# A change to a kernel

A Trainium2 kernel in raw Bass. Each change is traced through the code before it is run; then its result is given, and at the end why.

## The inputs

From the reference program:

~~~python
D_MODEL = 1024
BATCH = 1
SEQ = 256
DEPTH = 2
N_MIXERS = 2
N_META = 16
D_FF = 2816
CONV_WIDTH = 3
HEAD_DIM = 64
V_DIM = 2 * HEAD_DIM
N_HEADS = D_MODEL // (2 * HEAD_DIM)
ROT_DIM = HEAD_DIM // 4
ROPE_THETA = 500000.0
Q_BLOCK = 128
FRONT_PAD = Q_BLOCK - N_META
N_CONV_LAYERS = (DEPTH + N_MIXERS - 1) // N_MIXERS
N_ATTN_LAYERS = DEPTH // N_MIXERS
NORM_EPS = 1e-6
SUBLN_EPS = 1e-5
NEG_INF = -1e30
DEPTH_2 = 1
HEAD_DIM_2 = 128
DSA_HEADS = 4
MOBA_HEADS = 4
IDX_HEADS = 8
IDX_DIM = 64
DSA_TOPK_MAX = 256
MOBA_BLOCK = 256
MOBA_TOPK = 3
D_FF_2 = -(-8 * D_MODEL // 768) * 256
ROPE_THETA_2 = 10000.0
EPS = 1e-6
NEG = -1e30
DSA_Q_BLOCK = 128
MOBA_Q_BLOCK = 32
DSA_W = DSA_HEADS * HEAD_DIM_2
MOBA_W = MOBA_HEADS * HEAD_DIM_2
IN_SIZES = (DSA_W, DSA_W, DSA_W, IDX_HEADS * IDX_DIM, IDX_DIM, IDX_HEADS,
            MOBA_W, MOBA_W, MOBA_W, D_MODEL, D_MODEL)
IN_W = sum(IN_SIZES)
N_MOD = 6
_drawn_inputs = setup_inputs
def setup_inputs(seed=0):
    out = dict(first_inputs(seed))
    for name, value in second_inputs(seed + 1).items():
        if name != "x":
            out[name + "_2"] = value
    return out
def setup_inputs(seed=0):
    import zlib
    import numpy as np
    out = dict(_drawn_inputs(seed))
    spreads = {}
    factors = {'attn_subln_g': 4.648,
     'ln_ffn2': 3.121,
     'b_mod_2': 3.16,
     'g_mix_norm_2': 8.0,
     'g_ffn_norm_2': 6.875,
     'g_q_dsa_2': 8.0,
     'g_k_dsa_2': 8.0,
     'g_q_moba_2': 8.0,
     'g_k_moba_2': 8.0}
    for name, (base, spread) in spreads.items():
        noise = np.random.default_rng([zlib.crc32(name.encode()), seed]).standard_normal(out[name].shape)
        drawn = base * np.exp(spread * noise) if base else spread * noise
        out[name] = __import__('jax').numpy.asarray(drawn.astype(out[name].dtype))
    for name, factor in factors.items():
        out[name] = (out[name] * factor).astype(out[name].dtype)
    return out
~~~

## The kernel

This version passes the check below. Parts that the changes do not touch are left out, as marked.

~~~python
import math
from contextlib import ExitStack
import numpy as np
import concourse.bass as bass
from concourse import mybir
F32, F32R, BF16 = mybir.dt.float32, mybir.dt.float32r, mybir.dt.bfloat16
ACT = mybir.ActivationFunctionType
ALU = mybir.AluOpType
AX = mybir.AxisListType
P = 128
D = 1024
KT = D // P
SEQ, META = 256, 16
TOK = SEQ + META
# ... lines 15 to 50 left out
        self.name, self.units, self.tiles, self.T = name, units, tiles, tokens
        self.cols = SEQ + 2 if name == "gate_up" and plan["u"] > N_SHIFTED else tokens
        self.u0, self.t0 = plan["u"], plan["t"]
# ... lines 54 to 92 left out
    def bank(self, t):
        first = 2 * GROUP if self.name == "w_in" else GROUP
        return (t - self.t0) % 4 if self.quad and t >= self.t0 + first else (t + self.shift) % 8
def build(nc, w_units, mod_units, x_in, vectors, constants, tables2, out):
    ctx = ExitStack()
    with ctx:
# ... lines 99 to 103 left out
        stages = {}
# ... lines 105 to 139 left out
        H_UP4 = 6 * KT
# ... lines 141 to 161 left out
        qkv2 = {n: at(n, i * 4 * KB, [P, 4, SEQ]) for i, n in enumerate(("q_a", "k_a"))}
# ... lines 163 to 182 left out
        h = sb("h", [P, KT, TOK])
        mod = sb("mod", [P, 48])
        x_at = -(-nc.sbuf_base // 32) * 32
        x_bytes = KT * PITCH * 4
        sb("x_area", [P, (2 * x_bytes) // 4 - PITCH + TOK])
        x_hi = nc.alloc_sbuf_tensor_at("x_hi", [P, KT, PITCH], F32R, offset=x_at)
        x_lo = nc.alloc_sbuf_tensor_at("x_lo", [P, KT, PITCH], F32R, offset=x_at + x_bytes)
        f_at = -(-nc.sbuf_base // 32) * 32
        f = sb("f", [P, KT, TOK])
# ... lines 192 to 199 left out
        sq_sum = norm_part("sq_sum", 8 * TOK, [P, TOK])
        std_col = norm_part("std_col", 12 * TOK, [P, 4])
        r_col = norm_part("r_col", 12 * TOK + 32, [P, 4])
        rstd = norm_part("rstd", 12 * TOK + 64, [P, TOK])
# ... lines 204 to 211 left out
        silu_c = sb("silu_c", [P, KT])
        eps = sb("eps", [P, 4])
# ... lines 214 to 224 left out
        ones, ident, rot2, rot_i = (con[:, c * P:c * P + P] for c in range(4))
        rot1, cos1, sin1 = tab1[:, 0:P], tab1[:, P:P + TOK], tab1[:, P + TOK:P + 2 * TOK]
        ps = ctx.enter_context(nc.psum_tensor("ps", [P, 8, 512], F32))
# ... lines 228 to 233 left out
        S = {n: sem(n) for n in (
            "hi_ready", "lo_ready", "hi_piece", "lo_piece", "eps_ready", "lam_product", "warm_ready", "warmed", "weights_used", "tile_done", "tile_evicted",
            "x_hi_ready", "x_ready", "shift_ready", "act_in_ready", "a_hi_ready", "a_ready", "silu_done",
            "sq_ready", "sq_used", "sumsq_ready", "stats_done", "std_ready", "rstd_columns", "rstd_spread", "rstd_kept", "f_ready", "f_kept",
# ... lines 238 to 242 left out
            "rows_done", "row_sums", "row_scaled", "row_products", "row_roped", "rows_turned", "rows_stored",
# ... lines 244 to 246 left out
        class Count:
            def __init__(self):
                self.n = {}
            def up(self, name, k=1):
                self.n[name] = self.n.get(name, 0) + k
                return self.n[name]
            def now(self, name):
                return self.n.get(name, 0)
# ... lines 255 to 260 left out
        def side_bank(st):
            return (st.t0 + st.shift + 7) % 8
# ... lines 263 to 268 left out
        def _(sp):
# ... lines 270 to 300 left out
            sp.wait_ge(out_stored, 16 * KT)
        @block.gpsimd
        def _(gp):
# ... lines 304 to 307 left out
            for u in range(MOD_UNITS):
# ... lines 309 to 316 left out
                if u % MOD_PER == 0:
                    gp.wait_ge(S["x_ready"], X0["up", u // MOD_PER] + KT)
# ... lines 319 to 324 left out
        def _(pe):
# ... lines 326 to 355 left out
            def group(st, g, xs, i=0, x_base=None, bank_busy=None, between=None, halves=(0, 1)):
                for half in halves:
# ... lines 358 to 361 left out
                    for kk in range(4):
                        k = 4 * half + kk
                        hi_first = x_base is not None and k == 0 and st.u0 > 0
                        if hi_first:
                            pe.wait_ge(S["x_hi_ready"], x_base + 1)
                            for m in range(GROUP):
                                t = st.tile(g) + m
                                wait_bank(st, t, 8 * i)
                                if bank_busy is not None:
# ... lines 371 to 376 left out
                        if x_base is not None:
# ... lines 378 to 383 left out
                        for m in range(0 if not hi_first else GROUP, GROUP):
                            t = st.tile(g) + m
                            if k == 0:
                                wait_bank(st, t, 8 * i)
                                if bank_busy is not None:
                                    bank_busy(m)
                            ins = three_pass(ps[:, st.bank(t), 0:st.cols], u % RING, (kk * GROUP + m) * P,
                                             xs[0][:, k, 0:st.cols], xs[1][:, k, 0:st.cols], k == 0, k == KT - 1)
                            if k == KT - 1:
                                ins.then_inc(S["tile_done"], 1)
                        if between is not None:
                            for job in between.get(k, ()):
# ... lines 396 to 398 left out
            def paired(st, g, xs, bank_busy=None, between=None, halves=(0, 1)):
                for half in halves:
                    u = st.u0 + 2 * g + half + (1 if st.name == "w_in" else 0)
                    pe.wait_ge(S["lo_ready"], u + 1)
                    for n in range(8):
                        kk, pair = n % 4, n // 4
                        k = 4 * half + kk
                        for m in (2 * pair, 2 * pair + 1):
                            t = st.tile(g) + m
                            if k == 0:
                                wait_bank(st, t)
                                if bank_busy is not None:
                                    bank_busy(m)
                            ins = three_pass(ps[:, st.bank(t), 0:st.cols], u % RING, (kk * GROUP + m) * P,
                                             xs[0][:, k, 0:st.cols], xs[1][:, k, 0:st.cols], k == 0, k == KT - 1)
                            if k == KT - 1:
                                ins.then_inc(S["tile_done"], 1)
                        if n % 2 == 1 and between is not None:
                            for job in between.get(4 * half + n // 2, ()):
# ... lines 418 to 424 left out
                for m in tiles:
                    three_pass(ps[:, st.bank(st.t0 + m), 0:st.T], u % RING, (kk * 8 + m) * P,
                               xs[0][:, k, 0:st.T], xs[1][:, k, 0:st.T], k == 0, False)
            def k_outer(st, xs, a_base, done=(), done_units=0, busy=None):
                for n in range(st.units):
                    u = st.u0 + n
                    pe.wait_ge(S["lo_ready"], u + 1)
                    last = n == st.units - 1
                    order = [(kk, m) for kk in range(2) for m in range(8)]
                    if last:
                        order = [(kk, m) for m in range(8) for kk in range(2)]
                    if n < done_units:
                        order = [(kk, m) for kk, m in order if m not in done]
                    for kk, m in order:
                        k = 2 * n + kk
                        if m == 0:
                            pe.wait_ge(S["a_ready"], a_base + k + 1)
                        if k == 0:
                            wait_bank(st, st.t0 + m)
                            if busy is not None and m in busy:
                                busy[m]()
                        ins = three_pass(ps[:, st.bank(st.t0 + m), 0:st.T], u % RING, (kk * 8 + m) * P,
                                         xs[0][:, k, 0:st.T], xs[1][:, k, 0:st.T], k == 0, k == 2 * st.units - 1)
                        if k == 2 * st.units - 1:
                            ins.then_inc(S["tile_done"], 1)
                    if not last:
# ... lines 451 to 464 stand in the diff
                pe.wait_ge(S["sq_ready"], c.up("sq_ready", KT))
                for n, at_token in enumerate(starts(T)):
                    ins = pe.matmul(ps[:, bank + n, 0:1], sq[:, 1, at_token:at_token + P], ones[:, 0:1],
                                    start=False, stop=True)
                ins.then_inc(S["stats_done"], 1)
            def keep_busy(st, n):
                bank = st.bank(st.t0 + 3)
                for _ in range(n):
                    pe.matmul(ps[:, bank, 0:TOK], ident_b[:, :], mask[:, :], start=True, stop=True)
            def spread(T, bank):
                pe.wait_ge(S["rstd_columns"], c.up("rstd_columns"))
                for n, at_token in enumerate(starts(T)):
                    ins = pe.matmul(ps[:, bank, at_token:at_token + P], r_col[:, n:n + 1].broadcast_to([P, P]), ident,
                                    start=True, stop=True)
                ins.then_inc(S["rstd_spread"], 1)
            def stats(st, nx, evict=True, filler=8):
                if evict:
                    pe.wait_ge(S["f_ready"], c.up("f_ready", COPIED))
                column_sums_split(nx.T, st.bank(st.t0))
                keep_busy(st, 5)
                spread(nx.T, spread_bank(nx))
                keep_busy(st, filler)
            def mod_sums(part, bank, columns):
                pe.wait_ge(S["mod_used"], MOD_PER * (part + 1))
                for n in columns:
                    ins = pe.matmul(ps[:, bank, 288 + n:289 + n], mod_acc[part][:, n // 2, (n % 2) * P:(n % 2) * P + P],
                                    ones[:, 0:1], start=True, stop=True)
                if columns[-1] == 2 * MOD_PER - 1:
                    ins.then_inc(S["mod_psum"], 1)
            def wait_side(part, m=None):
# ... lines 495 to 507 stand in the diff
                            range(4 * (k - COPIED), 4 * (k - COPIED) + 4))
                        between[k] = [job] + between.get(k, [])
                if st.u0 == 0:
                    between = {6: [lambda: lambda_sums()]}
                bank_busy = None
                if st is stages["up", 4]:
# ... lines 514 to 520 stand in the diff
                    k, pair = n % 4, n // 4
                    for m in (2 * pair, 2 * pair + 1):
                        t = st.t0 + GROUP + m
                        if k == 0:
                            wait_bank(st, t)
# ... lines 526 to 534 stand in the diff
                ins.then_inc(S["weights_used"], 1)
                (paired if st.quad else group)(st, 1, (x_hi, x_lo), between=jobs, halves=(1,))
            def second_group_of_all():
                st = stages["up", 0]
                def product(m, k):
                    ins = three_pass(ps[:, st.bank(st.t0 + GROUP + m), 0:TOK], 2 + k // 4, (k % 4 * GROUP + m) * P,
                                     x_hi[:, k, 0:TOK], x_lo[:, k, 0:TOK], k == 0, k == KT - 1)
                    if k == KT - 1:
                        ins.then_inc(S["tile_done"], 1)
                    return ins
                for k in range(KT):
                    if k in (0, 6):
                        pe.wait_ge(S["lo_ready"], 3 + k // 6)
                    elif k == 4:
                        pe.wait_ge(S["lo_piece"], 5)
                    product(0, k)
# ... lines 551 to 564 stand in the diff
                        ins.then_inc(S["weights_used"], 1)
            def first_groups(st, x_base, part=None):
                group_0(st, x_base, part)
                if st.u0 == 0:
                    second_group_of_all()
                else:
                    second_group(st, part)
            def gate_up(n, x_base, part=None):
                st = stages["up", n]
                first_groups(st, x_base, part)
                with pe.Fori(0, 4) as i:
                    group(st, 2, (x_hi, x_lo), i)
                    group(st, 3, (x_hi, x_lo), i)
                group(st, 10, (x_hi, x_lo))
            pe.wait_ge(S["warm_ready"], 1)
            for n in range(WARM):
                ins = pe.matmul(ps[:, 0, 0:TOK], ident_b[:, :], mask[:, :], start=True, stop=True)
            ins.then_inc(S["warmed"], 1)
            gate_up(0, 0)
            k_outer(stages["down", 0], (a_hi, a_lo), A0["up", 0])
            conv = stages["conv_in"]
            stats(stages["down", 0], conv)
            first_groups(conv, X0["conv_in"], 0)
            with pe.Fori(0, 2) as i:
                group(conv, 2, (x_hi, x_lo), i)
                group(conv, 3, (x_hi, x_lo), i)
            k_outer(stages["conv_out"], (a_hi, a_lo), A0["conv_in"])
# ... lines 592 to 599 left out
            def bank7_free():
                for name, n in (("v_stored", c.now("turned")), ("rotation_read", c.now("rotated")),
                                ("head_std", c.now("head_sums")), ("act_in_ready", I0["qkv"] + c.now("head_spread"))):
                    if n:
                        pe.wait_ge(S[name], n)
            def turn(g, w):
                at_token = (0, META, META + P)[w]
                bank7_free()
                pe.wait_ge(S["tile_evicted"], qkv.evicted(qkv.t0 + GROUP * (V_GROUP[g] + 1)))
                for m in range(4):
                    ins = pe.transpose(ps[:, 7, m * P:(m + 1) * P], v1_T[:, m, at_token:at_token + P], ident)
                ins.then_inc(S["turned"], 1)
                c.up("turned")
            def rot(g, m, bank=7):
# ... lines 614 to 617 left out
                else:
                    pe.wait_ge(S["probs_ready"], 2 * c.now("scored"))
# ... lines 620 to 637 left out
            def turn_p(s):
# ... lines 639 to 641 left out
                for w, at_key in enumerate((0, META, META + P)[:s % 2 + 2]):
# ... lines 643 to 654 left out
            def head_sums(squares, bank, columns=range(8), last=7):
                for n in columns:
                    ins = pe.matmul(ps[:, bank, n:n + 1], squares[:, n // 2, (n % 2) * P:(n % 2) * P + P], ones[:, 0:1],
# ... lines 658 to 661 left out
            def head_spread(heads, banks):
                pe.wait_ge(S["head_columns"], c.now("head_sums"))
# ... lines 664 to 684 left out
            paired(qkv, 2, xs, between={
# ... lines 686 to 691 left out
            paired(qkv, 3, xs, between={
# ... lines 693 to 696 left out
            paired(qkv, 4, xs, between={
# ... lines 698 to 703 left out
            paired(qkv, 5, xs, between={
# ... lines 705 to 786 left out
            def small_group():
                u = w_in.u0
                pe.wait_ge(S["lo_ready"], u + 1)
                for k in range(KT):
                    pe.wait_ge(S["x_ready"], X0["w_in"] + k + 1)
                    for m in range(2):
                        if k == 0:
                            wait_bank(w_in, w_in.t0 + m)
                        ins = three_pass(ps[:, m, 0:SEQ], u % RING, (k * 2 + m) * P, x_hi[:, k, 0:SEQ],
                                         x_lo[:, k, 0:SEQ], k == 0, k == KT - 1)
                        if k == KT - 1:
# ... lines 798 to 800 left out
            def bank7_free():
                for name, n in (("v_stored", c.now("turned")), ("rotation_read", c.now("rotated")),
                                ("head_std", c.now("head_sums")), ("tab_stored", c.now("tab_turned")),
                                ("rows_stored", c.now("rows_turned")), ("o_evicted", c.now("pv_done"))):
# ... lines 805 to 821 left out
            def idx_scores(r):
# ... lines 823 to 827 left out
                for b, i in enumerate(heads):
# ... lines 829 to 849 left out
            def rows(j, between):
                for half in range(2):
# ... lines 852 to 856 left out
                    for n, (kk, qt) in enumerate(order):
# ... lines 858 to 871 left out
                        ins = pe.matmul(dst, xh, wl, start=False, stop=k == KT - 1)
                        if k == KT - 1:
                            ins.then_inc(S["rows_done"], 1)
                        if n % 2 == 1:
                            for job in between.get(4 * half + n // 2, ()):
# ... lines 877 to 879 left out
            def first_gates(between):
                u = w_in.u0 + 15
                pe.wait_ge(S["lo_ready"], u + 1)
                for n in range(8):
# ... lines 884 to 890 left out
                    if n % 2 == 1:
                        for job in between.get(n // 2, ()):
                            job()
                ins.then_inc(S["weights_used"], 1)
            def scores2(s):
# ... lines 896 to 898 left out
                bias = sel[:, qt, 0:n] if which == 1 else mask[:, TOK - P:TOK]
# ... lines 900 to 903 left out
                pe.wait_ge(S["probs_ready"], 2 * c.now("scored"))
                for comp in range(2):
# ... lines 906 to 908 left out
                    ins = pe.matmul(ps[:, 4 + comp, 0 if which == 1 else n - P:n], ident_b[:, :], bias,
# ... lines 910 to 912 left out
            def turn_p2(s):
                n = s % 2 + 1
                pe.wait_ge(S["weights_ready"], c.up("weights_ready"))
                pe.wait_ge(S["pT_ready"], c.now("p_turned"))
# ... lines 917 to 936 left out
            group(w_in, 0, xs, between={1: [lambda: key_and_weights()]})
# ... lines 938 to 952 left out
            paired(w_in, 7, xs, between={5: [lambda: turn_rows(3, 1)]}, halves=(1,))
            paired(w_in, 8, xs, between={
# ... lines 955 to 957 left out
            paired(w_in, 9, xs, between={
# ... lines 959 to 962 left out
            pe.wait_ge(S["probs_ready"], 2 * c.now("scored"))
            pe.wait_ge(S["pT_ready"], c.now("p_turned"))
# ... lines 965 to 971 left out
        def _(dve):
# ... lines 973 to 982 left out
            def split_to(u_end):
                while nxt[0] < min(u_end, n_units):
                    if quarters[0]:
                        low_piece(4 - quarters[0])
                    else:
                        low_part(nxt[0])
                        nxt[0] += 1
# ... lines 990 to 1004 left out
            def gated_eviction(n, g, i=0):
# ... lines 1006 to 1013 left out
                dve.tensor_tensor(gate, ps[:, b:b + 2, 0:C], bcast(rstd, C), ALU.mult).then_inc(S["tile_evicted"], 2)
                dve.wait_ge(S["tile_done"], t + 4 + 8 * i)
                dve.tensor_tensor(up, ps[:, b + 2:b + 4, 0:C], bcast(rstd, C), ALU.mult).then_inc(S["tile_evicted"], 2)
# ... lines 1017 to 1030 left out
            def gate_up(n, mod_work=iter(())):
                st = stages["up", n]
                for g in range(2):
                    split_to(st.u0 + 2 * g + 5)
                    gated_eviction(n, g)
                split_to(st.u0 + 9)
# ... lines 1037 to 1073 left out
            def down(n, mod_work=iter(())):
                st = stages["down", n]
                for n, u in enumerate(range(nxt[0], end_of(st) + 1)):
                    for _ in range((1, 1, 2, 1, 2, 1, 2, 1, 0)[n]):
                        next(mod_work, None)
                    split_to(u + 1)
            def add_square(m, T, last=7):
                if m == 0 or m > last:
                    return
                dve.wait_ge(S["sq_ready"], c.now("sq_ready") + m + 1)
                first = sq[:, 0, 0:T] if m == 1 else sq_sum[:, 0:T]
                if m > 1:
                    dve.wait_ge(S["sq_used"], c.now("sq_used") + m - 1)
                dve.tensor_tensor(sq_sum[:, 0:T], first, sq[:, m % 2, 0:T], ALU.add)\
# ... lines 1088 to 1091 left out
            def root(T, between=None):
                n = 2 if T == 2 * P else 3
                dve.wait_ge(S["std_ready"], c.up("std_ready"))
                dve.reciprocal(r_col[:, 0:n], std_col[:, 0:n]).then_inc(S["rstd_columns"], 1)
                if between is not None:
                    between()
                dve.wait_ge(S["rstd_spread"], c.up("rstd_spread"))
            def shift_columns(shift):
                dve.wait_ge(S["shift_ready"], 1)
                dve.tensor_tensor(x_lo[:, :, SEQ:SEQ + 2], shift.unsqueeze(2).broadcast_to([P, KT, 2]),
                                  x_hi[:, :, SEQ:SEQ + 2].bitcast(F32), ALU.subtract)
            def tail(st, gain, nx, next_gain, shift=None, normed=True):
                T = st.T
                off = TOK - T
                split_to(nx.u0 + (1 if st is stages["attn_out"] else 2))
                if normed:
                    for m in range(8):
                        add_square(m, T, last=6)
                        if m < COPIED:
                            dve.wait_ge(S["sq_ready"], c.now("sq_ready") + m + 1)
# ... lines 1112 to 1115 left out
                    dve.wait_ge(S["f_ready"], c.now("f_ready"))
                    root(T, between=lambda: low_piece(1))
                pieces = {2: lambda: low_piece(1), 4: lambda: low_piece(1)} if st is stages["attn_out"] else None
                update_and_prepare(T, off, gain, next_gain, shift, normed, nx, spread=ps[:, spread_bank(nx), :],
                                   src=None if normed else st, between=pieces)
# ... lines 1121 to 1124 left out
            def update_and_prepare(T, off, gain, next_gain, shift, normed, nx, update=True, spread=None, src=None, between=None):
                n_h = c.now("h_ready")
                n_v = c.now("vec_chain")
                deferred = shift is None
                last = 7 if deferred else 6
                hi, lo = x_hi, x_lo
                for m in range(8 + 2):
                    if update and m < 8 and normed:
# ... lines 1133 to 1136 left out
                        dve.tensor_tensor(pair_a[:, m % 2, 0:T], f[:, m, 0:T], spread[:, 0:T], ALU.mult)\
                           .then_inc(S["vec_chain"], 1)
                        c.up("vec_chain")
                    if m >= 2 and nx is not None:
# ... lines 1141 to 1154 left out
                                                 hi[:, k, 0:T].bitcast(F32), ALU.mult, ALU.subtract)\
                           .then_inc(S["x_ready"], 1)
                    if between is not None and m in between:
                        between[m]()
                if update:
                    c.up("h_ready", 8)
                if nx is None:
                    return
                squares_done(last)
                if deferred:
                    return
                low_piece(1)
                root(T, between=lambda: low_piece(1))
                for m in range(8 + 2):
                    if m < 8:
                        dve.tensor_tensor(f[:, m, 0:T], h[:, m, off:off + T], spread[:, 0:T], ALU.mult)\
                           .then_inc(S["vec_chain"], 1)
                        c.up("vec_chain")
                    k = m - 1
                    if 0 <= k < 8:
                        dve.wait_ge(S["vec_chain"], c.now("vec_chain") - (1 if m < 8 else 0))
                        dve.tensor_scalar(f[:, k, 0:T], f[:, k, 0:T], next_gain[:, k:k + 1], shift[:, k:k + 1],
                                          ALU.mult, ALU.add).then_inc(S["full_ready"], 1)
                    k = m - 2
                    if k >= 0:
                        dve.wait_ge(S["x_hi_ready"], c.up("x_hi_ready"))
                        dve.tensor_tensor(lo[:, k, 0:T], f[:, k, 0:T], hi[:, k, 0:T].bitcast(F32),
# ... lines 1182 to 1191 stand in the diff
                split_to(nx.u0 + 5)
            def ln(layer, which):
                at_col = V_LN + 8 * (6 * layer + which)
                return vec[:, at_col:at_col + 8]
            dve.memset(eps[:, 0:1], EPS).then_inc(S["eps_ready"], 1)
            dve.memset(eps[:, 1:2], SUBLN_EPS)
            dve.memset(ident_b[:, :], 0.0)
            dve.memset(mask[:, :], 0.0).then_inc(S["warm_ready"], 1)
            dve.memset(eps[:, 3:4], P * EPS)
            dve.wait_ge(vectors_loaded, 16)
            for n in range(4):
                dve.tensor_scalar(g_out[:, 8 * n:8 * n + 8], ln(n // 2, 1 + 4 * (n % 2)), 0.5, None, ALU.mult)
            dve.tensor_scalar(g_out[:, 48:49], vec[:, V_SUB:V_SUB + 1], 1.0 - LAMBDA_INIT, None, ALU.mult)
            dve.tensor_tensor(lam[:, 0:2], vec[:, V_LAM:V_LAM + 4:2], vec[:, V_LAM + 1:V_LAM + 4:2], ALU.mult)\
               .then_inc(S["lam_product"], 1)
            def first_low(k):
                for (first, _), loaded in zip(H_PARTS, h_loaded):
                    if k == first:
                        dve.wait_ge(loaded, 16)
                dve.wait_ge(S["x_hi_ready"], c.up("x_hi_ready"))
                dve.scalar_tensor_tensor(x_lo[:, k, :TOK], h[:, k, :], ln(0, 0)[:, k:k + 1],
                                         x_hi[:, k, 0:TOK].bitcast(F32), ALU.mult, ALU.subtract).then_inc(S["x_ready"], 1)
            def first_piece(n):
                cols = slice(n * UNIT // 4, (n + 1) * UNIT // 4)
                dve.wait_ge(*((S["hi_piece"], n + 1) if n < 3 else (S["hi_ready"], 1)))
                dve.tensor_tensor(w_lo[:, 0, cols], raw[:, 0, cols], w_hi[:, 0, cols].bitcast(F32),
# ... lines 1218 to 1237 left out
            split_to(3)
# ... lines 1239 to 1252 left out
            split_to(4)
# ... lines 1254 to 1263 left out
            for g in range(6):
                split_to(conv.u0 + 2 * g + 5)
                t = conv.t0 + GROUP * g
                b = t % 8
                if g < 4:
                    for q, dst in enumerate((pair_a, pair_b)):
                        dve.wait_ge(S["tile_done"], t + 2 + 2 * q)
                        dve.tensor_tensor(dst[:, :, :], ps[:, b + 2 * q:b + 2 * q + 2, 0:TOK], bcast(rstd, TOK),
# ... lines 1272 to 1287 left out
                else:
                    for q, dst in enumerate((pair_a, pair_b)):
# ... lines 1290 to 1294 left out
                        dve.tensor_tensor(dst[:, :, :], ps[:, b + 2 * q:b + 2 * q + 2, 0:TOK], bcast(rstd, TOK),
# ... lines 1296 to 1299 left out
                    for q, src in enumerate((pair_a, pair_b)):
# ... lines 1301 to 1318 left out
            def evict4(st, g, dst, T, scaled, pairs=(0, 1)):
                t = st.tile(g)
                for m in (2 * pair for pair in pairs):
                    b = st.bank(t + m)
                    dve.wait_ge(S["tile_done"], t + m + 2)
                    if scaled:
                        ins = dve.tensor_tensor(dst[:, m:m + 2, :], ps[:, b:b + 2, 0:T], bcast(rstd, T), ALU.mult)
# ... lines 1326 to 1329 left out
            def maxima(n, scale, by=None):
                s = c.now("scored")
# ... lines 1332 to 1335 left out
                if by is None:
                    ins = dve.tensor_scalar(col[:, 2:4], col[:, 0:2], -scale, None, ALU.mult)
# ... lines 1338 to 1340 left out
            def factors():
                s = c.now("weights_ready")
# ... lines 1343 to 1345 left out
                chain(dve.reciprocal(col[:, 6:8], col[:, 4:6]))
# ... lines 1347 to 1368 left out
            def head_roots(first=0, last=7):
                dve.wait_ge(S["head_std"], c.up("head_std"))
                dve.reciprocal(head_col[:, 8 + first:9 + last], head_col[:, first:last + 1]).then_inc(S["head_columns"], 1)
# ... lines 1372 to 1482 left out
            def rotation(dst, which, x, r=None):
                cos, sin = tab[:, 2 * which, :], tab[:, 2 * which + 1, :]
                dve.wait_ge(S["rotated"], c.up("rotated"))
                if r is None:
# ... lines 1487 to 1492 left out
                if r is None:
# ... lines 1494 to 1502 left out
            def idx_add(r):
# ... lines 1504 to 1507 left out
                for b, i in enumerate(heads):
# ... lines 1509 to 1531 left out
            def row_roots(n, qt=None):
                first, end = (0, 8) if qt is None else (4 * qt, 4 * qt + 4)
                dve.wait_ge(S["head_std"], c.up("head_std"))
                dst = q_col[:, n // 2, :] if n % 2 == 0 else head_col[:, 8 + first:8 + end]
                dve.reciprocal(dst, head_col[:, first:end]).then_inc(S["head_columns"], 1)
            def row_rope(n, qt):
                if n % 2 == 0:
                    j = ROW_QK[n]
                    src = ps[:, ROW_BANKS[j % 2][qt], :].rearrange("p (a n) -> p a n", a=HEADS2)
                    dve.wait_ge(S["row_sums"], 2 * n + qt + 1)
# ... lines 1542 to 1562 left out
            def normalise(s):
                n = P * (s % 2 + 1)
                col = factors()
                dve.wait_ge(S["p_turned"], c.now("p_turned"))
# ... lines 1567 to 1574 left out
            split_to(u0 + 4)
# ... lines 1576 to 1580 left out
            split_to(u0 + 5)
# ... lines 1582 to 1584 left out
            split_to(u0 + 6)
# ... lines 1586 to 1664 left out
            split_to(u0 + 23)
            store(9, gates[:, 8:12, :])
            split_to(u0 + 25)
# ... lines 1668 to 1672 left out
            split_to(u0 + 26)
            store(10, gates[:, 12:16, :])
            dsa, moba, w_out = stages["br_dsa"], stages["br_moba"], stages["w_out"]
            split_to(end_of(dsa) + 3)
# ... lines 1677 to 1682 left out
            split_to(end_of(moba) + 2)
# ... lines 1684 to 1712 left out
        def _(act):
# ... lines 1714 to 1733 left out
            def split_to(u_end):
                while nxt[0] < min(u_end, n_units):
                    high_part(nxt[0])
                    nxt[0] += 1
            def gated(n, g, i=0):
# ... lines 1739 to 1743 left out
                else:
                    for j in range(2):
                        ins = act.activation(pair_a[:, j, 0:T], pair_a[:, j, 0:T], ACT.Silu, bias=pair_a[:, j, T:T + 1])
                    ins.then_inc(S["silu_done"], 1)
                act.wait_ge(S["act_in_ready"], I0["up", n] + g + 1 + 2 * i)
                act.activation(a_of[T][0][:, bass.ds(2 * g + 4 * i, 2), 0:T], pair_b[:, :, 0:T], ACT.Copy)\
                   .then_inc(S["a_hi_ready"], 1)
            def gate_up(n):
                st = stages["up", n]
                for g in range(2):
                    split_to(st.u0 + 2 * g + 5)
                    gated(n, g)
                split_to(st.u0 + 9)
                with act.Fori(0, 4) as i:
                    u = st.u0 + 9
                    gated(n, 2, i)
                    high_part(u, i)
                    high_part(u + 1, i)
                    gated(n, 3, i)
                    high_part(u + 2, i)
                    high_part(u + 3, i)
                nxt[0] = st.u0 + 25
                gated(n, 10)
            def square(m, src, T):
                if m >= 2:
                    act.wait_ge(S["sq_used"], c.now("sq_used") + max(1, m - 2))
# ... lines 1770 to 1780 stand in the diff
                off = TOK - T
                split_to(nx.u0 + (1 if st is stages["attn_out"] else 2))
                table(ACT.Sqrt)
                if normed:
                    for m in range(8):
                        act.wait_ge(S["tile_done"], st.t0 + m + 1)
                        square(m, ps[:, st.bank(st.t0 + m), 0:T], T)
# ... lines 1788 to 1794 stand in the diff
            def prepare(T, off, next_gain, full, bank, hi=x_hi, pieces=()):
                for m in range(8):
                    act.wait_ge(S["h_ready"], c.up("h_ready"))
                    if not full:
                        act.activation(hi[:, m, 0:T], h[:, m, off:off + T], ACT.Identity,
                                       scale=next_gain[:, m:m + 1]).then_inc(S["x_hi_ready"], 1)
                    square(m, h[:, m, off:off + T], T)
                    if m in pieces:
# ... lines 1803 to 1815 stand in the diff
                return vec[:, at_col:at_col + 8]
            act.wait_ge(S["eps_ready"], 1)
            act.activation(eps[:, 2:3], eps[:, 0:1], ACT.Square)
            act.wait_ge(vectors_loaded, 16)
            def first_high(k):
                for (first, _), loaded in zip(H_PARTS, h_loaded):
                    if k == first:
                        act.wait_ge(loaded, 16)
                act.activation(x_hi[:, k, 0:TOK], h[:, k, :], ACT.Identity, scale=ln(0, 0)[:, k:k + 1])\
                   .then_inc(S["x_hi_ready"], 1)
            def first_piece(n):
                cols = slice(n * UNIT // 4, (n + 1) * UNIT // 4)
                act.wait_ge(first_loaded[n] if n < 3 else raw_loaded[0], 16)
                act.activation(w_hi[:, 0, cols], raw[:, 0, cols], ACT.Copy)\
                   .then_inc(S["hi_piece" if n < 3 else "hi_ready"], 1)
            def second_half(n):
                cols = slice(n * UNIT // 2, (n + 1) * UNIT // 2)
                act.wait_ge(first_loaded[3] if n == 0 else raw_loaded[1], 16)
                act.activation(w_hi[:, 1, cols], raw[:, 1, cols], ACT.Copy)\
                   .then_inc(S["hi_piece" if n == 0 else "hi_ready"], 1)
            for k in range(4):
                first_high(k)
                first_piece(k)
            for m in range(2):
                square(m, h[:, m, :], TOK)
            for n in range(2):
                second_half(n)
                for k in (4 + 2 * n, 5 + 2 * n):
                    first_high(k)
            nxt[0] = 2
            split_to(3)
            for m in range(2, 8):
                if m == 4:
                    split_to(4)
                    act.wait_ge(S["lam_sums"], 1)
                    act.activation(lam[:, 2:4], ps[:, 7, 0:2], ACT.Exp).then_inc(S["lam_exp"], 1)
# ... lines 1852 to 1858 stand in the diff
            conv = stages["conv_in"]
            tail(stages["down", 0], conv, ln(0, 2))
            before_evictions(conv, side_bank(conv))
            for g in range(6):
                split_to(conv.u0 + 2 * g + 5)
                if g >= 4:
                    for q, src in enumerate((pair_a, pair_b)):
                        k = 4 * (g - 4) + 2 * q
                        act.wait_ge(S["act_in_ready"], I0["conv_in"] + 2 * (g - 4) + q + 1)
                        act.activation(a_hi[:, k:k + 2, 0:TOK], src[:, :, :], ACT.Copy).then_inc(S["a_hi_ready"], 1)
            up1, up2, qkv, up3, w_in = (stages["up", 1], stages["up", 2], stages["qkv"], stages["up", 3], stages["w_in"])
            tail(stages["conv_out"], up1, ln(0, 4))
            before_evictions(up1, side_bank(up1))
            gate_up(1)
            tail(stages["down", 1], up2, ln(1, 0))
            before_evictions(up2, side_bank(up2))
            gate_up(2)
            tail(stages["down", 2], qkv, ln(1, 2))
            before_evictions(qkv, side_bank(qkv))
            def soften(n, scale):
                s = c.now("scored")
                c.up("scored")
                col = small[:, s % 4, :]
                act.wait_ge(S["max_ready"], s + 1)
                if s:
                    act.wait_ge(S["weights_ready"], s)
                for comp in range(2):
                    act.activation(pair_a[:, comp, 0:n], ps[:, 4 + comp, 0:n], ACT.Exp, bias=col[:, 2 + comp:3 + comp],
                                   scale=scale[comp], accum_out=col[:, 4 + comp:5 + comp]).then_inc(S["probs_ready"], 1)
# ... lines 1888 to 1901 left out
            def store_v(n):
                g, w = n // 3, n % 3
                act.wait_ge(S["turned"], n + 1)
                act.activation(v1[:, w, 4 * g:4 * g + 4, :], ps[:, 7, :].rearrange("p (a n) -> p a n", a=4),
                               ACT.Identity, scale=is_meta[:, 0:1] if w == 0 else 1.0).then_inc(S["v_stored"], 1)
            def subln_std(part):
# ... lines 1908 to 1911 left out
                act.activation(head_col[:, cols], ps[:, 7, cols], ACT.Sqrt,
                               bias=eps[:, 1:2], scale=1.0 / P).then_inc(S["head_std"], 1)
# ... lines 1914 to 1917 left out
            def split():
                split_to(nxt[0] + 1)
            split()
            split()
            table(ACT.Exp)
            split()
# ... lines 1924 to 1932 left out
            split()
# ... lines 1934 to 1938 left out
            split()
            store_o(3)
            split()
# ... lines 1942 to 1945 left out
            split()
# ... lines 1947 to 1952 left out
            split()
# ... lines 1954 to 1957 left out
            split()
# ... lines 1959 to 1967 left out
            split()
# ... lines 1969 to 1978 left out
            split()
# ... lines 1980 to 1994 left out
            before_evictions(up3, side_bank(up3))
            gate_up(3)
            tail(stages["down", 3], w_in, None, full=True)
            def row_squares(n, qt):
# ... lines 1999 to 2003 left out
                ins.then_inc(S["row_sums"], 1)
            def row_std(n, qt=None):
                cols = slice(0, 8) if qt is None else slice(4 * qt, 4 * qt + 4)
                act.wait_ge(S["row_sums"], 2 * n + (2 if qt is None else qt + 1))
                act.wait_ge(S["head_columns"], 3 + ROW_ROOTS[n] + (qt or 0))
                bias, scale = (eps[:, 3:4], 1.0) if n % 2 == 0 else (eps[:, 0:1], 1.0 / P)
                act.activation(head_col[:, cols], row_sum[:, cols], ACT.Sqrt, bias=bias, scale=scale)\
                   .then_inc(S["head_std"], 1)
            def row_scale(n, qt):
# ... lines 2013 to 2016 left out
                for m in range(HEADS2):
                    ins = act.activation(row_k[:, qt, m, :], ps[:, ROW_BANKS[j % 2][qt], m * P:(m + 1) * P], ACT.Identity,
                                         scale=head_col[:, 8 + 4 * qt + m:9 + 4 * qt + m])
# ... lines 2020 to 2059 left out
            split_to(w_in.u0 + 6)
            split()
# ... lines 2062 to 2064 left out
            split()
# ... lines 2066 to 2070 left out
            split()
            relu(2)
            split()
# ... lines 2074 to 2076 left out
            split()
            store_rows(0, 0)
            split()
# ... lines 2080 to 2086 left out
            split()
            store_rows(1, 0)
            split()
# ... lines 2090 to 2093 left out
            split()
# ... lines 2095 to 2100 left out
            split()
# ... lines 2102 to 2109 left out
            split()
# ... lines 2111 to 2118 left out
            split()
            store_rows(3, 0)
            split()
            split()
            store_rows(3, 1)
            split()
# ... lines 2125 to 2128 left out
            split()
# ... lines 2130 to 2135 left out
            split()
# ... lines 2137 to 2140 left out
            split()
            split()
            split()
# ... lines 2144 to 2148 left out
            split_to(end_of(dsa) + 3)
            split_to(end_of(moba) + 3)
# ... lines 2151 to 2155 left out
            act.activation(x_hi[:, :, SEQ:SEQ + 2], mod[:, 24:32].unsqueeze(2).broadcast_to([P, KT, 2]), ACT.Copy)\
               .then_inc(S["shift_ready"], 1)
            tail(stages["w_out"], up4, gain2[:, 8:16], normed=False)
            before_evictions(up4, side_bank(up4))
            gate_up(4)
            split_to(n_units)
            n_h = c.now("h_ready")
            for m in range(KT):
                act.wait_ge(S["h_ready"], n_h + m + 1)
                act.dma_start(out[:, m, :], h[:, m, META:TOK]).then_inc(out_stored, 16)
def _constants():
# ... lines 2167 to 2180 left out
    def table(tokens, dim, theta, block):
# ... lines 2182 to 2184 left out
        cos, sin = np.ones((P, tokens), f32), np.zeros((P, tokens), f32)
# ... lines 2186 to 2194 left out
def _layout(a):
# ... lines 2196 to 2200 left out
    def k_outer(w):
        return w.reshape(-1, 2, P, D).transpose(0, 2, 1, 3).reshape(-1, P, UNIT)
# ... lines 2203 to 2205 left out
    for i in range(2):
        units += [gate_up(a["ffn1_w_gu"][i]), k_outer(a["ffn1_w_down"][i])]
        if i == 0:
            w = a["conv_w_in"][0]
            units += [grouped(np.concatenate([pairs(w, [s for g in range(4) for s in (D + 256 * g, 2 * D + 256 * g)]),
                                              w[:, 0:D]], axis=1)),
                      k_outer(a["conv_w_out"][0])]
        else:
            w = a["attn_w_qkv"][0]
            v = 2 * D
            units += [grouped(pairs(w, [0, D, v, v + 256, 256, D + 256, 512, D + 512, v + 512, v + 768, 768, D + 768])),
# ... lines 2217 to 2220 left out
    small = np.concatenate([key, key, w[:, 2112:2120], np.zeros((D, 120), np.float32)], axis=1)
    units.append(small.reshape(KT, P, 256).transpose(1, 0, 2).reshape(1, P, UNIT))
# ... lines 2223 to 2227 left out
    x = np.concatenate([a["meta_tokens"], a["x"][0]], axis=0).reshape(TOK, KT, P).transpose(2, 1, 0)
# ... lines 2229 to 2240 left out
def kernel(**inputs):
# ... lines 2242 to 2249 left out
    out = nc.dram_tensor("out", (P, KT, SEQ), F32, kind="ExternalOutput").ap()
# ... lines 2251 to 2253 left out
    return np.ascontiguousarray(got.transpose(2, 1, 0)).reshape(1, SEQ, D)
~~~

## The check

Each version is built for the chip and then run in the instruction-level simulator with its race detector on. The run must end, and the outputs must be finite and agree with the reference within bounds. A version can fail by a data race, a semaphore race, a deadlock, NaN or inf, wrong values, a read of memory that it has not written, or a refusal by the build. The simulator fills memory that was never written with NaN and refuses most reads of bytes that still belong to an earlier tile.

## Change 1, to the kernel above

~~~diff
--- before.py
+++ after.py
@@ -451,14 +451,13 @@
                         ins.then_inc(S["weights_used"], 1)
             def starts(T):
                 return [0, P] if T == 2 * P else [0, P, T - P]
-            def column_sums(T, bank):
+            def row_sums(T, bank):
                 pe.wait_ge(S["sumsq_ready"], c.up("sumsq_ready"))
-                for n, at_token in enumerate(starts(T)):
-                    ins = pe.matmul(ps[:, bank, n:n + 1], sq_sum[:, at_token:at_token + P], ones[:, 0:1],
-                                    start=True, stop=True)
-                ins.then_inc(S["stats_done"], 1)
+                pe.matmul(ps[:, bank, 0:T], ones, sq_sum[:, 0:T], start=True, stop=True).then_inc(S["stats_done"], 1)
                 c.up("sq_ready", KT)
+                c.up("std_ready")
             def column_sums_split(T, bank):
+                c.up("std_ready")
                 pe.wait_ge(S["sumsq_ready"], c.up("sumsq_ready"))
                 for n, at_token in enumerate(starts(T)):
                     pe.matmul(ps[:, bank + n, 0:1], sq_sum[:, at_token:at_token + P], ones[:, 0:1], start=True, stop=False)
@@ -495,13 +494,13 @@
                 if part is not None and m in (None, 2):
                     pe.wait_ge(S["mod_evicted"], part + 1)
                 if m in (None, 3):
-                    pe.wait_ge(S["rstd_kept"], c.now("rstd_kept"))
+                    pe.wait_ge(S["std_ready"], c.now("std_ready"))
             def lambda_sums():
                 pe.wait_ge(S["lam_product"], 1)
                 pe.wait_ge(constants_loaded, 32)
                 pe.matmul(ps[:, 7, 0:2], ones, lam[:, 0:2], start=True, stop=True).then_inc(S["lam_sums"], 1)
             def group_0(st, x_base, part=None):
-                between = {KT - 2: [lambda: column_sums(st.T, side_bank(st))]}
+                between = {KT - 2: [lambda: row_sums(st.T, side_bank(st))]}
                 if part is not None:
                     for k in range(COPIED, KT):
                         job = (lambda columns: lambda: mod_sums(part, mod_bank(st), columns))(
@@ -514,7 +513,7 @@
                     bank_busy = lambda m: pe.wait_ge(S["h_ready"], H_UP4 + m + 1)
                 group(st, 0, (x_hi, x_lo), x_base=x_base, bank_busy=bank_busy, between=between)
             def second_group(st, part, jobs=None):
-                u, bank = st.u0 + 2, side_bank(st)
+                u = st.u0 + 2
                 jobs = {} if jobs is None else jobs
                 pe.wait_ge(S["lo_ready"], u + 1)
                 for n in range(8):
@@ -526,9 +525,6 @@
                             wait_side(part, m)
                         ins = three_pass(ps[:, st.bank(t), 0:st.cols], u % RING, (k * GROUP + m) * P,
                                          x_hi[:, k, 0:st.cols], x_lo[:, k, 0:st.cols], k == 0, False)
-                    if n == 1:
-                        spread(st.T, bank)
-                        c.up("rstd_kept")
                     if n % 2 == 1:
                         for job in jobs.get(n // 2, ()):
                             job()
@@ -551,14 +547,12 @@
                     product(1, k)
                     if k == 6:
                         pe.wait_ge(S["lam_exp"], 1)
-                        column_sums(TOK, side_bank(st))
+                        row_sums(TOK, side_bank(st))
                 for k in range(4):
                     product(2, k)
-                spread(TOK, side_bank(st))
-                c.up("rstd_kept")
                 for k in range(4, 8):
                     product(2, k)
-                pe.wait_ge(S["rstd_kept"], c.now("rstd_kept"))
+                pe.wait_ge(S["std_ready"], c.now("std_ready"))
                 for k in range(8):
                     ins = product(3, k)
                     if k == 3:
@@ -1182,10 +1176,12 @@
                                           ALU.subtract).then_inc(S["x_ready"], 1)
             def before_evictions(nx, part=None):
                 split_to(nx.u0 + (3 if nx is stages["up", 3] else 4))
-                root(nx.T, between=None if nx is stages["up", 0] else lambda: split_to(nx.u0 + (4 if nx is stages["up", 3] else 5)))
+                dve.wait_ge(S["std_ready"], c.up("std_ready"))
                 if nx.cols > nx.T:
                     dve.memset(rstd[:, nx.T:nx.cols], 1.0)
-                dve.tensor_copy(rstd[:, 0:nx.T], ps[:, side_bank(nx), 0:nx.T]).then_inc(S["rstd_kept"], 1)
+                dve.reciprocal(rstd[:, 0:nx.T], rstd[:, 0:nx.T]).then_inc(S["rstd_kept"], 1)
+                if nx is not stages["up", 0]:
+                    split_to(nx.u0 + (4 if nx is stages["up", 3] else 5))
                 if part is not None:
                     mod_evict(part, mod_bank(nx))
                 dve.wait_ge(S["rstd_kept"], c.up("rstd_kept"))
@@ -1770,11 +1766,14 @@
                 act.activation(sq[:, m % 2, 0:T], src, ACT.Square).then_inc(S["sq_ready"], 1)
             def table(func):
                 act.activation(eps[:, 2:3], eps[:, 0:1], func)
-            def root(T, bank, split=False):
+            def wide_root(T, bank):
+                act.wait_ge(S["stats_done"], c.up("stats_done"))
+                act.activation(rstd[:, 0:T], ps[:, bank, 0:T], ACT.Sqrt, bias=eps[:, 0:1], scale=1.0 / D)\
+                   .then_inc(S["std_ready"], 1)
+            def root(T, bank):
                 act.wait_ge(S["stats_done"], c.up("stats_done"))
                 n = 2 if T == 2 * P else 3
-                sums = ps[:, bank:bank + n, 0] if split else ps[:, bank, 0:n]
-                act.activation(std_col[:, 0:n], sums, ACT.Sqrt, bias=eps[:, 0:1], scale=1.0 / D)\
+                act.activation(std_col[:, 0:n], ps[:, bank:bank + n, 0], ACT.Sqrt, bias=eps[:, 0:1], scale=1.0 / D)\
                    .then_inc(S["std_ready"], 1)
             def tail(st, nx, next_gain, full=False, normed=True):
                 T = st.T
@@ -1788,7 +1787,7 @@
                         if m in (0, 1, 3, 5):
                             high_piece()
                     c.up("sq_used", 5)
-                    root(T, st.bank(st.t0), split=True)
+                    root(T, st.bank(st.t0))
                     for m in range(COPIED, 8):
                         act.activation(f[:, m, 0:T], ps[:, st.bank(st.t0 + m), 0:T], ACT.Copy).then_inc(S["f_kept"], 1)
                 prepare(T, off, next_gain, full, st.bank(st.t0), pieces=(2, 3, 4, 5) if st is stages["attn_out"] else ())
@@ -1803,13 +1802,13 @@
                         high_piece()
                 c.up("sq_used", 5 if full else 6)
                 if full:
-                    root(T, bank, split=True)
+                    root(T, bank)
                     for m in range(8):
                         act.wait_ge(S["full_ready"], c.up("full_ready"))
                         act.activation(hi[:, m, 0:T], f[:, m, 0:T], ACT.Copy).then_inc(S["x_hi_ready"], 1)
             def before_evictions(nx, bank):
                 split_to(nx.u0 + (4 if nx is stages["up", 3] else 5))
-                root(nx.T, bank)
+                wide_root(nx.T, bank)
                 split_to(nx.u0 + 5)
             def ln(layer, which):
                 at_col = V_LN + 8 * (6 * layer + which)
@@ -1852,7 +1851,7 @@
                 square(m, h[:, m, :], TOK)
             c.up("sq_used", 6)
             table(ACT.Sqrt)
-            root(TOK, side_bank(stages["up", 0]))
+            wide_root(TOK, side_bank(stages["up", 0]))
             split_to(5)
             act.activation(silu_c[:, :], vec[:, V_C:V_C + 8], ACT.Silu).then_inc(S["silu_c_ready"], 1)
             gate_up(0)
~~~

### Trace

1. The hunks in order.
- PE sums: `column_sums` becomes `row_sums`. One matmul with `ones` stationary and `sq_sum[:, 0:T]` moving writes `ps[:, bank, 0:T]`. A PE-side count of `std_ready` is added here and in `column_sums_split`.
- `wait_side`: for m of None or 3 it waits on `std_ready` instead of `rstd_kept`. `group_0` calls the new name.
- `second_group`: the local `bank` and the `spread` at n == 1 go.
- `second_group_of_all`: the `spread` goes, and the wait before tile 3 becomes `std_ready`.
- DVE `before_evictions`: `root` and the copy out of PSUM go. An in-place reciprocal of `rstd` comes, and the `split_to` moves after it.
- ACT: a new `wide_root` writes `rstd[:, 0:T]`. `root` loses its `split` argument, and its callers and `before_evictions` follow.

2. Arithmetic and legality of the matmul. A matmul computes `lhsT.T @ rhs`. With `ones` as a 128x128 block, every output partition p gets sum over q of `sq_sum[q, t]`. The result is therefore already broadcast over partitions, which the removed `spread` through `r_col` used to do. T is 272 or 256, within 512 fp32 columns of one bank. `lambda_sums` already uses the full `ones` as stationary against an fp32 operand, and the old `column_sums` paired `sq_sum` with `ones[:, 0:1]`, so the dtypes go together. `start=True, stop=True` overwrites all T columns. Closed.

3. ACT's new operand. `act.activation(rstd[:, 0:T], ps[:, bank, 0:T], ACT.Sqrt, bias=eps[:, 0:1], scale=1.0 / D)` reads [P, T] from PSUM and writes [P, T] to SBUF, both allowed for ScalarE. It gives sqrt(sum / 1024 + EPS), and the DVE reciprocal makes it 1/sqrt. This is the former value without the transposition. `eps[:, 0:1]` was already the bias. Closed on values.

4. Are the PSUM columns written before ACT reads them? The single matmul carries `.then_inc(S["stats_done"], 1)`, an increment on the producing instruction, and `wide_root` waits on `c.up("stats_done")`. The old `root` read only 2 or 3 columns; the new one reads 0:T, exactly what the matmul wrote. Closed.

5. Who overwrites the side bank afterwards? `side_bank` is `(st.t0 + st.shift + 7) % 8`, the bank of tile t0+7 in the ordinary map, which is m = 3 of the second group. Formerly the last reader was DVE's copy, hence `rstd_kept`. Now the only reader of the sums is ACT's Sqrt, and its completion raises `std_ready`. In `second_group`, n runs 0 to 7 with `k, pair = n % 4, n // 4`; n = 0 takes m = 0, 1 and n = 4 takes m = 2, 3, with `wait_side(part, m)` before the k = 0 product. Tile 3 therefore starts after ACT's read. In `second_group_of_all`, the wait stands before `product(3, 0)`. The bank conflict closes there.

6. Could `mod_sums` hit the side bank while ACT reads it? It writes columns 288 and up of `mod_bank(st)`, and at k = 7 it runs after `row_sums`. `mod_bank` is not printed. `wait_side` guards it at m = 2, which points to the sixth tile's bank rather than the seventh. The old ACT read stood in the same place, so the change adds only a longer read. A zero region shared with it would clear bits only, and each of these is a one-matmul group. No fault is seen in the printed lines.

7. Does PE's `std_ready` number match? ACT raises it once in `root` and once in `wide_root`, each after one step of `stats_done`. PE raises `stats_done` once in `row_sums` and once in `column_sums_split`, and each now does `c.up("std_ready")`. So PE's number equals the number of sums issued. First trips: up 0 gives 1 and waits for 1; `stats(down 0, conv)` makes 2; conv's `row_sums` makes 3 and its tile 3 waits for 3. At `w_out`, `normed=False` takes no ACT root in `tail`, so nothing should be counted there; up 4's `row_sums` then adds one. Counting sits inside the functions that raise `stats_done`, so a call in omitted lines keeps the pairing. All increments come from ACT in one queue, so no foreign increment can meet the wait. Closed.

8. DVE's numbers. `root` did `c.up("std_ready")`, then raised `rstd_columns` and waited for `rstd_spread`. `before_evictions` keeps the `std_ready` step and drops the other two. PE drops the matching `spread`, which consumed `rstd_columns` and raised `rstd_spread`. Both sides lose one per stage, so the `tail` uses remain paired. `rstd_kept` is still raised once and waited once per stage on DVE; PE no longer waits on it in the printed lines.

9. Does anything close a cycle? PE at tile 3 waits on ACT's `wide_root`, which waits on `stats_done` from PE's k = 6 job, issued before. ACT first does `split_to(nx.u0 + 5)` or 4, as before. The former PE wait on `rstd_columns` at n == 1 needed that same ACT step and DVE as well, and came earlier, so the new wait asks for less. DVE's moved `split_to(u0 + 5)` formerly ran after the reciprocal and before the `rstd_spread` wait; now it runs after the reciprocal too. For up 0, `lam_exp` comes from ACT at m == 4, before `wide_root`. No cycle.

10. Is ACT's write of `rstd` ordered after earlier readers? The printed readers are DVE evictions such as `bcast(rstd, C)`. Later on the DVE queue come the `add_square` instructions, and `sumsq_ready` rests on the finished sums. PE waits on it in `row_sums`, and ACT waits on `stats_done`. VectorE's queue is strict FIFO by the Trainium skill's PSUM page, but its VectorE page warns that back-to-back DVE instructions may overlap. Here a chain of `sq_ready`, `sq_used` and `h_ready` exchanges lies between the evictions and the last sum, and `gated` on ACT itself waits on `act_in_ready`, raised by work that used the evicted tiles. The write is ordered.

11. Do `rstd`'s bytes belong to something else at that earlier moment? Offsets 8 * TOK, 12 * TOK, +32 and +64 fit bytes: `sq_sum` is 4 * TOK bytes, the two columns 16 each, `rstd` beyond. They share one part with `sq_sum`, which is live at that time, and `std_col` beside it was written by ACT under the same wait. The body of `norm_part` is left out.

12. The DVE chain. `dve.reciprocal(rstd[:, 0:nx.T], rstd[:, 0:nx.T])` follows the wait on `std_ready`, so it reads finished bytes; input and output coincide exactly. For up 4 the memset covers 256:258, disjoint from ACT's 0:256. Its completion before use rests on the following DVE instruction's `rstd_kept`, at which the evictions wait, with the reciprocal between.

13. `sq_sum` reuse: DVE's next write follows its wait on `std_ready`, hence after ACT, hence after the matmul's read. `std_col` and `r_col` are now touched only by the `tail` and full path, each round closed by `rstd_spread`. Closed.

14. Names: `bank` in `second_group` has no remaining use in its printed body; `root(T, bank)` matches both callers; `wide_root` has its callers; the PE function `row_sums` does not clash with the string key of the semaphore.

15. Weighing. The riskiest new access is ACT's write of `rstd`, formerly a DVE-only buffer. It is closed by `pe.wait_ge(S["sumsq_ready"], ...)` and `act.wait_ge(S["stats_done"], ...)`. The other one, tile 3 over the side bank, is closed by the `std_ready` wait. What remains is omitted callers and the aliasing of `rstd`. The forecast is a pass.

Verdict before the run: it passes the check (chance of passing: 86 in 100).

### Result

The version passed the check. It also gave the right result on a Trainium2 chip.

## Why change 1 passed

A near version read memory that it had not written, or went out of bounds:

~~~text
RuntimeError: Attempt to read data for sbuf tensor rstd_87 (id: 55) accessed memory that's uninitialized
~~~

From that version to this one:

~~~diff
--- before.py
+++ after.py
@@ -1767,9 +1767,12 @@
             def table(func):
                 act.activation(eps[:, 2:3], eps[:, 0:1], func)
-            def root(T, bank, split=False):
+            def wide_root(T, bank):
+                act.wait_ge(S["stats_done"], c.up("stats_done"))
+                act.activation(rstd[:, 0:T], ps[:, bank, 0:T], ACT.Sqrt, bias=eps[:, 0:1], scale=1.0 / D)\
+                   .then_inc(S["std_ready"], 1)
+            def root(T, bank):
                 act.wait_ge(S["stats_done"], c.up("stats_done"))
                 n = 2 if T == 2 * P else 3
-                sums = ps[:, bank:bank + n, 0] if split else ps[:, bank, 0:n]
-                act.activation(std_col[:, 0:n], sums, ACT.Sqrt, bias=eps[:, 0:1], scale=1.0 / D)\
+                act.activation(std_col[:, 0:n], ps[:, bank:bank + n, 0], ACT.Sqrt, bias=eps[:, 0:1], scale=1.0 / D)\
                    .then_inc(S["std_ready"], 1)
             def tail(st, nx, next_gain, full=False, normed=True):
@@ -1785,5 +1788,5 @@
                             high_piece()
                     c.up("sq_used", 5)
-                    root(T, st.bank(st.t0), split=True)
+                    root(T, st.bank(st.t0))
                     for m in range(COPIED, 8):
                         act.activation(f[:, m, 0:T], ps[:, st.bank(st.t0 + m), 0:T], ACT.Copy).then_inc(S["f_kept"], 1)
@@ -1800,5 +1803,5 @@
                 c.up("sq_used", 5 if full else 6)
                 if full:
-                    root(T, bank, split=True)
+                    root(T, bank)
                     for m in range(8):
                         act.wait_ge(S["full_ready"], c.up("full_ready"))
@@ -1806,7 +1809,5 @@
             def before_evictions(nx, bank):
                 split_to(nx.u0 + (4 if nx is stages["up", 3] else 5))
-                act.wait_ge(S["stats_done"], c.up("stats_done"))
-                act.activation(rstd[:, 0:nx.T], ps[:, bank, 0:nx.T], ACT.Sqrt, bias=eps[:, 0:1], scale=1.0 / D)\
-                   .then_inc(S["std_ready"], 1)
+                wide_root(nx.T, bank)
                 split_to(nx.u0 + 5)
             def ln(layer, which):
@@ -1851,5 +1852,5 @@
             c.up("sq_used", 6)
             table(ACT.Sqrt)
-            root(TOK, side_bank(stages["up", 0]))
+            wide_root(TOK, side_bank(stages["up", 0]))
             split_to(5)
             act.activation(silu_c[:, :], vec[:, V_C:V_C + 8], ACT.Silu).then_inc(S["silu_c_ready"], 1)
~~~

ScalarE now puts the square root itself in `rstd`, and DVE turns it over in place with `dve.reciprocal(rstd[:, 0:nx.T], rstd[:, 0:nx.T])`. So every stage that DVE takes through `before_evictions` needs its own ACT write of `rstd[:, 0:T]` before the `std_ready` step that DVE waits for there. The easiest place to miss is the first stage: ACT does not reach `up` 0 through `before_evictions`, but through a separate call after `table(ACT.Sqrt)`.

Here that call is `wide_root(TOK, side_bank(stages["up", 0]))`, which writes all 272 columns. The near version left `root(TOK, side_bank(stages["up", 0]))`, while its `before_evictions` already held the wide activation inline. That `root` wrote `std_col[:, 0:n]` and still raised `std_ready`. DVE's wait was therefore met, the counts agreed, and its reciprocal likely made the first read of `rstd`. The message names that tensor as uninitialized; it does not name the instruction.

The rule comes from the code and the message: a semaphore step says that an instruction ended, not which buffer it filled. The matmul with `ones` gives each partition the full sum, so the values hold without `spread`.

The trace in hindsight. The forecast was right. Steps 2 to 4 and 7 carry it: the broadcast sum, the ACT write of `rstd`, and equal counts of `std_ready`. The trace never asked who writes `rstd` first for `up` 0. Step 14 says only "`wide_root` has its callers", and step 7's "up 0 gives 1" counts a semaphore step that the near version raised too. Step 10 tests the write against earlier readers, not against the first read. Step 6 rested on the unprinted `mod_bank`, step 10 partly on the unprinted line that raises `sumsq_ready`, step 11 on the unprinted body of `norm_part`, and step 7 on unprinted callers. The passing simulator run raises no fault in those places, and the chip run gave the right result.

To carry over. When a change moves a result to another buffer behind an unchanged semaphore, check each call that raises it, the separate first-stage call included, for a write of the new buffer before the first read.
